# A change to a kernel

A Trainium2 kernel in raw Bass. Each change is traced through the code before it is run; then its result is given, and at the end why.

## The inputs

From the reference program:

~~~python
D_MODEL = 2048
BATCH = 1
SEQ = 256
DEPTH = 1
CHUNK = 64
PLE_DIM = 256
DN_HEADS = 16
DN_HEAD_DIM = 128
DN_WIDTH = DN_HEADS * DN_HEAD_DIM
SHORT_CONV = 4
CONV_CH = D_MODEL
CONV_KERNEL = 31
N_BRANCHES = 2
EPS = 1e-6
IN_SIZES = (3 * DN_WIDTH,
            DN_WIDTH,
            DN_HEADS,
            DN_HEADS,
            2 * CONV_CH,
            CONV_CH,
            N_BRANCHES * D_MODEL)
IN_COLS = sum(IN_SIZES)
N_HEADS = 16
QK_NOPE_DIM = 128
ROPE_DIM = 64
V_HEAD_DIM = 128
Q_LORA_RANK = 512
KV_LORA_RANK = 512
MLA_WIDTH = N_HEADS * V_HEAD_DIM
CONV_WIDTH = D_MODEL
CONV_K = 3
ROPE_THETA = 10000.0
RMS_EPS = 1e-6
BLOCK_Q = 128
IN_SPLIT = [
    Q_LORA_RANK,
    KV_LORA_RANK,
    ROPE_DIM,
    MLA_WIDTH,
    CONV_WIDTH,
    CONV_WIDTH,
    CONV_WIDTH,
    CONV_WIDTH,
    D_MODEL,
    D_MODEL,
]
IN_TOTAL = sum(IN_SPLIT)
_drawn_inputs = setup_inputs
def setup_inputs(seed=0):
    out = dict(first_inputs(seed))
    for name, value in second_inputs(seed + 1).items():
        if name != "x":
            out[name + "_2"] = value
    return out
def setup_inputs(seed=0):
    import zlib
    import numpy as np
    out = dict(_drawn_inputs(seed))
    spreads = {}
    factors = {'b_gate': 8.0,
     'b_dw': 2.892,
     'ln_b': 6.536,
     'pre_norm_g_2': 2.822,
     'q_a_norm_g_2': 8.0,
     'kv_a_norm_g_2': 8.0,
     'post_norm_g_2': 5.432}
    for name, (base, spread) in spreads.items():
        noise = np.random.default_rng([zlib.crc32(name.encode()), seed]).standard_normal(out[name].shape)
        drawn = base * np.exp(spread * noise) if base else spread * noise
        out[name] = __import__('jax').numpy.asarray(drawn.astype(out[name].dtype))
    for name, factor in factors.items():
        out[name] = (out[name] * factor).astype(out[name].dtype)
    return out
~~~

## The kernel

This version passes the check below. Parts that the changes do not touch are left out, as marked.

~~~python
from contextlib import ExitStack
import concourse.bass as bass
from concourse import mybir
ALU = mybir.AluOpType
ACT = mybir.ActivationFunctionType
AX = mybir.AxisListType
F32 = mybir.dt.float32
F32R = mybir.dt.float32r
I32 = mybir.dt.int32
P = 128
TOK = 256
TT = TOK // P
D = 2048
KT = D // P
NB = 512
NJ = D // NB
CT = NB // P
# ... lines 18 to 27 left out
HEADS, DK = 16, 128
# ... lines 29 to 39 left out
TURNS_YA = NJ
TURNS_FC = TURNS_YA + NJ - 1
TURNS_YC = TURNS_FC + 2 * NJ
# ... lines 43 to 77 left out
OP_M, OP_ATTN, OP_Y = 0, NJ, 2 * NJ
# ... lines 79 to 109 left out
        self.kn, self.hn, self.bn = len(halves), sum(n for n, _ in halves), blocks
def plan():
    full = (2, HALF)
    order = [
# ... lines 114 to 132 left out
        ("YC", 1, [full] * 16, 4),
# ... lines 134 to 147 left out
def at_block(hl, lag):
    return (hl - lag) // 8 - 1 if hl >= 8 + lag and (hl - lag) % 8 == 0 else None
# ... lines 150 to 153 left out
        self.eng, self.sem, self.n = eng, sem, 0
# ... lines 155 to 172 left out
def build_layer(nc, t, out):
    PH, HALVES = plan()
    ctx = ExitStack()
    sems = {}
    def sem(name):
        if name not in sems:
            sems[name] = ctx.enter_context(nc.semaphore(name))
        return sems[name]
# ... lines 181 to 191 left out
    tok = lambda a: a.rearrange("(t p) n -> p t n", p=P)
# ... lines 193 to 200 left out
    with ctx:
# ... lines 202 to 231 left out
        r1h, r1l = sb("r1h", [P, KT, TOK], F32R), sb("r1l", [P, KT, TOK], F32R)
# ... lines 233 to 268 left out
        with ExitStack() as st:
# ... lines 270 to 272 left out
            cy = s1("cy", [P, GH, TOK])
            cth = s1("cth", [P, TT, NB])
            kT, us = s1("kT", [P, GH, TOK]), s1("us", [P, TT, GH, DK])
            ktok, qT = s1("ktok", [P, TT, GH, DK]), s1("qT", [P, GH, TOK])
            kbe, ke = s1("kbe", [P, TT, GH, DK]), s1("ke", [P, TT, GH, DK])
# ... lines 278 to 293 left out
            gy = sb("gy", [P, TT, D], F32, st)
            assert nc.sbuf_base <= arena_at + 4 * 4 * 1024 + 64
        tail_at = delta_at + 2 * KT * TOK * 4
        with ExitStack() as st:
# ... lines 298 to 304 left out
            r2h, r2l = s1("r2h", [P, KT, TOK], F32R), s1("r2l", [P, KT, TOK], F32R)
            gpost, gple = s1("gpost", [P, D]), s1("gple", [P, D])
        ptok = pth[:, 0].rearrange("p (t n) -> p t n", t=TT)
# ... lines 308 to 315 left out
            pT = s1("pT", [P, GH, SCORES])
            ost = s1("ost", [P, TT, GH, VD])
            c3 = s1("c3", [P, CT, TOK])
            krT = s1("krT", [P, TOK])
            mx, nmx, den, rec = [s1(n, [P, TT, GH]) for n in ("mx", "nmx", "den", "rec")]
            assert nc.sbuf_base <= own_end
            s1("pad_f", [P, (tail_at - nc.sbuf_base) // 4])
            cg = s1("cg", [P, TT, NB])
            u2pad = s1("u2pad", [P, CT, TAPS2 - 1 + TOK])
            zs = s1("zs", [P, TT, NB])
            rtmp = s1("rtmp", [P, 2, TT, GH, ROPE // 2])
            wc2 = s1("wc2", [P, CT, TAPS2])
            amask = s1("amask", [P, SCORES])
            assert nc.sbuf_base <= tail_at + 2 * D * 4
        turn_land = pT[:].rearrange("p h n -> p (h n)")[:, 0:TT * NB]
        zsT = zs[:].rearrange("p t n -> p (t n)").rearrange("p (a n) -> p a n", a=CT)
        qa_t, kva_t = kvst[:, :, 0], kvst[:, :, 1]
        with ExitStack() as st:
            s1 = lambda n, shape, dt=F32: sb(n, shape, dt, st)
            thm, thc = s1("thm", [P, TT, D]), s1("thc", [P, TT, D])
            oin = s1("oin", [P, 2, TT, NB])
            thz = s1("thz", [P, TT, NB])
            assert nc.sbuf_base <= own_end
# ... lines 339 to 346 stand in the diff
        landed = [sem(f"raw_landed{i}") for i in range(RAW)]
        hi_ready, lo_ready, w_used = sem("hi_ready"), sem("lo_ready"), sem("w_used")
        acc_free = [sem("acc0_free"), sem("acc1_free")]
        def used(ph, hl, i=0):
            return HL + ph.h0 + hl + 1 + i * ph.hn
        def freed(ph, bl, i=0):
            return 2 * ((ph.b0 + bl) // 2) + 2 + i * ph.bn
        block = ctx.enter_context(nc.Block())
        @block.sync
        def _(sp):
            def load(ph, cl, src, i=0, shape=None):
                k = ph.k0 + cl
                if k >= RAW:
                    last = max(h for h, (c, _, _) in enumerate(HALVES) if c == k - RAW)
                    sp.wait_ge(lo_ready, LO_CREDIT + last + 1 + i * ph.hn)
                elif not isinstance(i, int):
                    sp.wait_ge(lo_ready, LO_CREDIT + 2 * (k - RAW) + 1 + i * ph.hn)
                a, b = shape or (CHUNK_KT, NB)
                dst = raw[:, k % RAW, 0:a * b].rearrange("p (a b) -> p a b", a=a)
                sp.dma_start(dst, src).then_inc(landed[k % RAW], 16)
            def load_block(ph, bl, w, col, i=0, cl=None):
                cl = 4 * bl if cl is None else cl
                for c in range(KT // CHUNK_KT):
                    load(ph, cl + c, w[:, CHUNK_KT * c:CHUNK_KT * (c + 1), bass.ds(col, NB)], i)
            for x in range(TT):
                sp.dma_start(xt[:, x], tok(t["x"][0])[:, x]).then_inc(sem(f"x_landed{x}"), 16)
# ... lines 373 to 430 left out
            for name, w in (("YM", w_o_mla), ("YC", w_o_conv)):
# ... lines 432 to 435 left out
            for x in range(TT):
                for j in range(NJ):
                    js = slice(j * NB, (j + 1) * NB)
                    sp.wait_ge(sem("out_ready"), NJ * x + j + 1)
                    sp.dma_start(tok(out[0])[:, x, js], outst[:, x, js]).then_inc(sem("out_done"), 16)
            sp.wait_ge(sem("out_done"), 16 * TT * NJ)
        @block.gpsimd
        def _(pool):
# ... lines 444 to 450 left out
            def rsqrt(dst, src, scale, ready, value, post=None, half=None, square=None):
# ... lines 452 to 455 left out
                if post is not None:
                    c.link(g.tensor_scalar(dst, dst, post, None, ALU.mult))
                if half is not None:
# ... lines 459 to 462 left out
            pool.dma_start(ba_const[:, 0, :], t["a_log"][0].partition_broadcast(P)).then_inc(sem("small_landed"), 16)
            pool.dma_start(ba_const[:, 1, :], t["dt_bias"][0].partition_broadcast(P)).then_inc(sem("small_landed"), 16)
            pool.dma_start(inv_f[:], t["inv_freq"][0].partition_broadcast(P)).then_inc(sem("small_landed"), 16)
# ... lines 466 to 503 left out
            def turn(src, land, n):
                pool.dma_start(tok(turn_dram), src).then_inc(sem("turn_out"), 16)
                pool.wait_ge(sem("turn_out"), 16 * n)
                for q in range(P // TURN):
                    pool.dma_start(land[q * TURN:(q + 1) * TURN].rearrange("p (m c) -> p m c", c=P),
                                   turn_dram[:, q * P:(q + 1) * P].rearrange("(m t) c -> t m c", t=TURN)).then_inc(sem("turn_landed"), 16)
            def bias(i):
                pool.dma_start(bgt[:, 0, :], t["b_gate"][0, bass.ds(i * NB, NB)].partition_broadcast(P)).then_inc(sem("bias_landed"), 16)
                pool.dma_start(bgt[:, 1, :], t["b_gate"][0, bass.ds(i * NB + D, NB)].partition_broadcast(P)).then_inc(sem("bias_landed"), 16)
# ... lines 513 to 527 left out
            def turn_gate(j):
# ... lines 529 to 531 left out
                turn(sz0[:], u[:].rearrange("p t n -> p (t n)"), j + 1)
# ... lines 533 to 567 left out
            def decay_rows(i):
                heads = bass.ds(i * GH, GH)
                for x in range(TT):
                    pool.dma_start(egc_rep[:, :, x * P:(x + 1) * P], egc_dram[x, heads].partition_broadcast(P)).then_inc(sem("egc_landed"), 16)
# ... lines 572 to 579 left out
            def delta_out(d):
                pool.wait_ge(sem("oT_lo"), 2 * (d + 1))
                for n, tile in ((0, oh), (1, ol)):
                    pool.dma_start(oT_dram[n, bass.ds(d, 1)].rearrange("a p n -> p (a n)"),
                                   tile[:].rearrange("p a b -> p (a b)")).then_inc(sem("oT_out"), 16)
                pool.wait_ge(sem("oT_out"), 32 * (d + 1))
# ... lines 586 to 610 left out
            reload(uT_dram, (r1h, r1l), PH["QKVZ"], NJ - 1, 0)
            columns_k(NJ - 1, False)
            for q in range(1, NJ - 1):
                reload(uT_dram, (r1h, r1l), PH["QKVZ"], NJ - 1, q)
            delta_out(NJ - 2)
            reload(uT_dram, (r1h, r1l), PH["QKVZ"], NJ - 1, NJ - 1)
            def load_gate(kind, j, n):
                src = gate_dram[kind, bass.ds(j, 1)].rearrange("a p n -> p (a n)")
                pool.dma_start(gth[n].rearrange("p t n -> p (t n)"), src).then_inc(sem(f"tile_landed{n}"), 16)
            pool.wait_ge(sem("gate_out"), 16 * 2 * NJ)
            pool.wait_ge(sem("qk_done"), NJ)
            load_gate(1, 0, 0)
            pool.wait_ge(sem("k_scaled"), NJ)
            load_gate(1, 1, 1)
            for j in range(2, NJ):
                pool.wait_ge(sem("gy_ready"), j - 1)
                load_gate(1, j, j % 2)
            pool.wait_ge(sem("gy_ready"), NJ - 1)
            load_gate(0, 0, 0)
            reload(oT_dram, (r1h, r1l), PH["YB"], 0, 0)
            delta_norm(3)
            reload(oT_dram, (r1h, r1l), PH["YB"], 0, 1)
            reload(oT_dram, (r1h, r1l), PH["YB"], 0, 2)
            delta_out(3)
            reload(oT_dram, (r1h, r1l), PH["YB"], 0, 3)
            pool.wait_ge(sem("gy_ready"), NJ)
            load_gate(0, 1, 1)
            for j in range(NJ - 1):
                pool.wait_ge(sem("m_ready"), OP_M + j + 1)
# ... lines 640 to 649 stand in the diff
                    pool.wait_ge(sem("op_ready"), j - 1)
                pool.dma_start(xres[:, j % 2], tok(t["x"][0])[:, :, j * NB:(j + 1) * NB]).then_inc(sem(f"tile_landed{j % 2}"), 16)
                if j == 1:
                    rsqrt(stat[:, 6:8], stat[:, 4:6], 1.0 / D, sem("square_ready"), SQ_MIX)
            rsqrt(stat[:, 10:11], stat[:, 8:9], 0.25 / D, sem("square_ready"), SQ_PLE)
            rsqrt(stat[:, 11:12], stat[:, 9:10], 0.25 / D, sem("square_ready"), SQ_PLE1)
            pool.wait_ge(sem("op_ready"), OP_H2 - OP_X1 + NJ)
            pool.dma_start(tok(x2_dram), mix[:]).then_inc(sem("once_landed"), 16)
            rsqrt(stat[:, 14:16], stat[:, 12:14], 1.0 / D, sem("square_ready"), SQ_X2, half=stat[:, 40:42], square=stat[:, 42:44])
            c.link(g.memset(amask[:], 0.0))
            for at in (0, 2 * P):
                m = amask[:, at:at + P]
                c.link(g.affine_select(out=m, in_=m, compare_op=ALU.is_ge, fill=-1e30, base=0, pattern=[[-1, P]], channel_multiplier=1))
            pool.sem_inc(sem("mask_ready"), 1)
            rsqrt(stat[:, 48:50], stat[:, 44:46], 1.0 / LORA, acc_free[0], freed(PH["QA"], 0))
            rsqrt(stat[:, 50:52], stat[:, 46:48], 1.0 / LORA, acc_free[1], freed(PH["KVA"], 0))
            pool.sem_inc(sem("ost_free"), 1)
            pool.sem_inc(sem("ct_free"), 1)
            c.restart()
            for i in range(NJ):
                pool.wait_ge(sem("ost_ready"), i + 1)
                c.step()
                pool.dma_start(o_dram[bass.ds(i, 1)].rearrange("a p n -> p (a n)"), ost[:].rearrange("p t h d -> p (t h d)")).then_inc(sem("o_out"), 16)
                pool.wait_ge(sem("o_out"), i * 16 + 16)
                pool.sem_inc(sem("ost_free"), 1)
                pool.wait_ge(acc_free[1], freed(PH["FC"], 5, i))
                turn(cg[:], turn_land, 2 * i + 1 + TURNS_FC)
                pool.wait_ge(acc_free[1], freed(PH["FC"], 7, i))
                turn(zs[:], turn_land, 2 * i + 2 + TURNS_FC)
                pool.wait_ge(sem("c_lo"), i + 1)
                c.step()
                for n, r in enumerate((r1h, r1l)):
# ... lines 682 to 686 left out
            for j in range(NJ):
                if j >= 2:
                    pool.wait_ge(sem("m_tr"), MTR_ATTN + j - 1)
                pool.dma_start(oin[:, j % 2].rearrange("p t n -> p (t n)"), o_dram[j]).then_inc(sem(f"tile_landed{j % 2}"), 16)
            pool.dma_start(gpost2[:], t["post_norm_g_2"].partition_broadcast(P)).then_inc(sem("gains_landed"), 16)
            pool.wait_ge(sem("cT_out"), 32 * NJ)
            for q in range(NJ):
                reload(cT_dram, (r2h, r2l), PH["FZ"], 0, q)
            for j in range(NJ - 1):
                pool.wait_ge(sem("m_ready"), OP_Y + j + 1)
                turn(thz[:], oin[:, 0].rearrange("p t n -> p (t n)"), TURNS_YC + j + 1)
            pool.wait_ge(sem("m_ready"), OP_Y + NJ)
            pool.dma_start(x2r[:], tok(x2_dram)).then_inc(sem("once_landed"), 16)
# ... lines 700 to 702 left out
        def _(act):
# ... lines 704 to 714 left out
            def sig(ins, name, value):
                ins.then_inc(sem(name), 1)
                act.wait_ge(sem(name), value)
# ... lines 718 to 726 left out
            def x_hi(m):
                stationary_hi(r1h, 2 * m, m % 4, [pc[:, 2 * m + q, R_GPRE:R_GPRE + 1] for q in range(2)],
# ... lines 729 to 760 left out
            def half_tanh(dst, s, done, name=None, half=lambda n: 0.5):
                act.wait_ge(w_used, done)
                for n in range(TT):
                    ins = A(dst[:, n], acc[:, s, n], ACT.Tanh, scale=half(n))
                    if name is None:
# ... lines 766 to 833 left out
            def z_steps(hl):
                if at_block(hl, 0) is not None:
# ... lines 836 to 847 left out
            def own(ph, hl, i, first):
                for n, (evac, _, pad, (_, conv_end), silu, back) in enumerate(OWN_FIRST if first else OWN):
                    if hl == back + 1 and n < 2:
# ... lines 851 to 856 left out
                        squares = cy[:].rearrange("p h n -> p (h n)")
# ... lines 858 to 863 left out
                for n, (evac, _, pad, (_, conv_end), silu, back) in enumerate(OWN_FIRST if first else OWN):
# ... lines 865 to 877 left out
                    if hl == silu and n < 2:
# ... lines 879 to 881 left out
                        sig(A(cth[:].rearrange("p t n -> p (t n)"), cy[:].rearrange("p h n -> p (h n)"), ACT.Tanh, scale=0.5),
                            "cth_ready", i * 3 + (n + 1))
            def first_taps(hl):
                for n, (_, _, _, (conv, _), _, _) in enumerate(OWN_FIRST):
                    if hl == conv - 1 and n < 2:
# ... lines 887 to 889 left out
                        for h in range(GH):
                            ins = A(cy[:, h], cpad[:, h, 0:TOK], ACT.Copy, scale=wq4[:, n, h, 0:1])
# ... lines 892 to 898 left out
            def delta(hl, dv):
# ... lines 900 to 902 left out
                if hl == 9:
                    act.wait_ge(sem("conv4_done"), dv(3, 4))
                    sig(A(cth[:].rearrange("p t n -> p (t n)"), cy[:].rearrange("p h n -> p (h n)"), ACT.Tanh, scale=0.5),
# ... lines 906 to 918 left out
                if hl == 16:
                    for x in range(TT):
                        act.wait_ge(sem("uw_done"), dv(4, x + 1))
                        sig(nc.scalar.copy(us[:, x].rearrange("p h d -> p (h d)"), X[:, x]), "u_ready", dv(2, x + 1))
# ... lines 923 to 999 left out
                for hl in range(ph.hn):
                    ahead(ph, hl, i)
                    delta(hl, dv)
                    own(ph, hl, i, False)
                z_tanh(ph, i)
                c.restart()
            dv = lambda per, n: (NJ - 1) * per + n
            ph = PH["YB"]
            for hl in range(ph.hn):
                ahead(ph, hl)
                delta(hl, dv)
            def transposed_hi(banks, dst, tr, tr_value, name, value, scale):
                act.wait_ge(sem(tr), tr_value)
                for q in range(2):
                    sig(A(dst(q), X[:, banks[q]].rearrange("p (a b) -> p a b", a=2), ACT.Copy, scale=scale), name, value - 1 + q)
            def merged_hi(dst, j, base, tr):
                transposed_hi((0, 1), lambda q: dst[:, CT * j + 2 * q:CT * j + 2 * q + 2],
                              "m_tr", tr, "m_hi", 2 * (base + j) + 2, 0.5)
            def turned_hi(dst, tile, j, base, turn):
                act.wait_ge(sem("m_turned"), turn)
                for q in range(2):
                    sig(A(dst[:, CT * j + 2 * q:CT * j + 2 * q + 2], tile[:, 2 * q:2 * q + 2], ACT.Copy, scale=0.5), "m_hi", 2 * (base + j) + q + 1)
# ... lines 1022 to 1029 stand in the diff
                for x in range(TT):
                    c.link(A(dst(x), acc[:, s, x], ACT.Copy, scale=scale(x)))
                for x in range(TT):
                    A(scratch(x), dst(x), ACT.Square, accum_out=ssq(x)).then_inc(acc_free[s], 1)
                act.wait_ge(acc_free[s], freed(ph, bl, i))
            act.wait_ge(sem("small_done"), SMALL_P)
            sig(nc.scalar.copy(pTh[:].rearrange("p a b -> p (a b)"), X[:, 2]), "p_hi", 1)
            ph = PH["MIX"]
            def mix_block(j):
                evac_square(lambda x: mix[:, x, j * NB:(j + 1) * NB], lambda x: stat[:, 16 + NJ * x + j:17 + NJ * x + j],
                            lambda x: e[:, x, 0:NB], ph, j, 0)
# ... lines 1041 to 1046 stand in the diff
            mix_block(NJ - 1)
            def stationary_block(dst, j, base, scale=lambda kt: 1.0):
                act.wait_ge(sem("op_tr"), base - OP_X1 + j + 1)
                bank0 = op_bank(base, j)
                for q in range(2):
                    for a in range(2):
                        kt = CT * j + 2 * q + a
                        ins = A(dst[:, kt], X[:, bank0 + q, a * TOK:(a + 1) * TOK], ACT.Copy, scale=scale(kt))
                        if a == 0:
                            c.inc(ins)
                    sig(ins, "op_hi", 2 * (base + j) + q + 1)
            def projected(n):
                act.wait_ge(w_used, used(PH["PLEP"], 2 * n + 1))
                for x in range(TT):
                    c.inc(nc.scalar.copy(e[:, x, (2 * n + 1) * NB:(2 * n + 2) * NB], X[:, op_bank(OP_X1, n) + x]))
                c.wait()
                for x in range(TT):
                    nc.scalar.copy(e[:, x, 2 * n * NB:(2 * n + 1) * NB], acc[:, n, x]).then_inc(acc_free[n], 1)
            ph = PH["PLEP"]
            for hl in range(ph.hn):
                ahead(ph, hl)
                if hl == 1:
                    projected(0)
                if hl == 3:
                    stationary_block(r1h, 0, OP_X1)
# ... lines 1072 to 1081 left out
            for hl in range(ph.hn):
                if hl < ph.hn - 1:
                    ahead(ph, hl)
                if hl in (0, 1, 3):
                    stationary_block(r1h, (hl + 3) // 2, OP_X1)
                if at_block(hl, 0) is not None:
                    ple_gate(at_block(hl, 0))
                if at_block(hl, 1) is not None:
# ... lines 1090 to 1103 left out
            def first_hi(x):
# ... lines 1105 to 1108 left out
                for kt in range(CT):
                    cols = slice(x * P, (x + 1) * P)
                    ins = A(r2h[:, kt, cols], X[:, kt // 2, kt % 2 * TOK + x * P:kt % 2 * TOK + (x + 1) * P], ACT.Copy, scale=pc[:, kt, R_GPRE2:R_GPRE2 + 1])
# ... lines 1112 to 1126 left out
            for hl in range(PH["QA"].hn):
                ahead(PH["QA"], hl)
                if hl in (0, 2, 3):
                    stationary_block(r2h, max(1, hl), OP_H2, gain2)
# ... lines 1131 to 1136 left out
            act.wait_ge(sem("once_landed"), LANDED_X2_OUT)
# ... lines 1138 to 1140 left out
            for hl in range(PH["KVA"].hn):
                ahead(PH["KVA"], hl)
                if hl == 4:
                    stationary_block(r1h, 0, OP_LAT, gain)
# ... lines 1145 to 1155 left out
            def conv_branch_hi(i):
                act.wait_ge(sem("c_ready"), i + 1)
                act.wait_ge(sem("ct_free"), i + 1)
                sig(nc.scalar.copy(r1h[:, 2 * CT:3 * CT].rearrange("p a b -> p (a b)"), c3[:].rearrange("p a b -> p (a b)")), "c_hi", i + 1)
            for i in range(ph.iters):
                for hl in range(ph.hn):
                    ahead(ph, hl, i)
                    if hl == 3 and i == 0:
                        stationary_block(r1h, 1, OP_LAT, gain)
# ... lines 1165 to 1199 left out
                    if hl == 7 and i == 0:
                        conv_branch_hi(NJ - 1)
                    if hl == 8:
                        half_tanh(thm[:, :, bass.ds(i * NB, NB)], 0, used(ph, 7, i), half=half_rstd2)
                half_tanh(thc[:, :, bass.ds(i * NB, NB)], 1, used(ph, 15, i), half=half_rstd2)
            def z_tanh2(j):
                if j:
                    act.wait_ge(acc_free[1 - j % 2], freed(PH["FZ"], j - 1))
                act.wait_ge(sem("ct_free"), NJ + 1)
                half_tanh(thz, j % 2, used(PH["FZ"], 8 * j + 7), "tanh_ready", half_rstd2)
            def heads_steps(hl):
                if at_block(hl, 0) is not None:
                    z_tanh2(at_block(hl, 0))
                if at_block(hl, 3) is not None:
                    merged_hi(r1h, at_block(hl, 3), OP_ATTN, MTR_ATTN + at_block(hl, 3) + 1)
            ph = PH["FZ"]
            for hl in range(ph.hn):
                ahead(ph, hl)
                heads_steps(hl)
            for hl in range(PH["YM"].hn):
                ahead(PH["YM"], hl)
                if hl < 4:
                    heads_steps(ph.hn + hl)
# ... lines 1223 to 1230 stand in the diff
                            lambda x: thz[:, x], ph, j, 0)
# ... lines 1232 to 1237 stand in the diff
            for x in range(TT):
                js = slice((NJ - 1) * NB, NJ * NB)
                if x == 0:
                    act.wait_ge(sem("out_tile0"), 1)
                else:
                    act.wait_ge(w_used, used(ph, ph.hn - 1))
                c.link(nc.scalar.copy(outst[:, x, js], acc[:, 1, x]))
                A(thz[:, x], outst[:, x, js], ACT.Square, accum_out=stat[:, 51 + NJ * (x + 1):52 + NJ * (x + 1)]).then_inc(acc_free[1], 1)
        @block.vector
        def _(dve):
            c = Chain(dve, sem("dve_order"))
            V = nc.vector
            TC2 = TT * GH
            def sig(ins, name, value):
                ins.then_inc(sem(name), 1)
                dve.wait_ge(sem(name), value)
            def split(h, i=0, hn=0):
                if h >= len(HALVES):
                    return
                k, x, n = HALVES[h]
                dve.wait_ge(hi_ready, h + 1 + i * hn)
                V.tensor_tensor(w_lo[:, h % HL, 0:n], raw[:, k % RAW, x * HALF:x * HALF + n],
                                w_hi[:, h % HL, 0:n].bitcast(F32), ALU.subtract).then_inc(lo_ready, 1)
# ... lines 1261 to 1269 left out
            def turned(dst, land, n):
                dve.wait_ge(sem("turn_landed"), TURN_LANDED * n)
                return V.transpose(dst.rearrange("p a (m t) -> p m a t", t=TURN), land.rearrange("p (m a t) -> p m a t", a=CT, t=TURN))
# ... lines 1273 to 1331 left out
            def x_lo(m):
                sig(stationary_lo(r1h, r1l, 2 * m, X[:, m % 4], lambda kt: pc[:, kt, R_GPRE:R_GPRE + 1], "op_hi", 2 * OP_HT + m + 1), "op_lo", 2 * OP_HT + m + 1)
# ... lines 1334 to 1370 left out
            def glu(ph, bl, i, sg_free, value):
                dve.wait_ge(acc_free[0], sg_free)
                if value is not None:
# ... lines 1374 to 1460 left out
            def gate_turned(j):
                sig(turned(szT[:, j * CT:(j + 1) * CT], u[:].rearrange("p t n -> p (t n)"), j + 1), "szT_ready", j + 1)
            for hl in range(ph.hn):
                ahead(ph, hl)
                if at_block(hl, 1) is not None:
                    z_gate(at_block(hl, 1))
                if at_block(hl, 7) is not None:
# ... lines 1468 to 1476 left out
            def short_conv(hl, n, conv, conv_end, value, tap0):
# ... lines 1478 to 1482 left out
                for k, h in steps[len(steps) * (hl - conv) // m:len(steps) * (hl - conv + 1) // m]:
                    c.wait(GH - 1)
                    win, w = cpad[:, h, k:k + TOK], wq4[:, n, h, k:k + 1]
                    if k == 0:
                        c.inc(V.tensor_scalar(cy[:, h], win, w, None, ALU.mult))
                    else:
                        c.inc(V.scalar_tensor_tensor(cy[:, h], win, w, cy[:, h], ALU.mult, ALU.add))
# ... lines 1490 to 1492 left out
            def own(ph, hl, i, tap0=0):
# ... lines 1494 to 1500 left out
                for n, (_, _, _, (conv, conv_end), silu, back) in enumerate(OWN_FIRST if tap0 else OWN):
                    if conv <= hl <= conv_end and n < 2:
                        short_conv(hl, n, conv, conv_end, i * 3 + (n + 1), tap0)
                    if hl == silu and n < 2:
                        dve.wait_ge(sem("cth_ready"), i * 3 + (n + 1))
                        sig(V.scalar_tensor_tensor(flat((qT, kT)[n]), flat(cth), 1.0, flat(cy), ALU.add, ALU.mult), "s_ready", i * 2 + (n + 1))
                    if hl == back + 2 and n < 2:
                        dve.wait_ge(sem("tok_ready"), i * 2 + (n + 1))
                        sig(V.tensor_reduce(col(8 + n), cy[:].rearrange("p a n -> p (a n)").rearrange("p (m d) -> p m d", d=DK), AX.X, ALU.add),
# ... lines 1510 to 1516 left out
            def delta(hl, dv):
                if hl == 14:
                    dve.wait_ge(sem("egc_landed"), dv(32, 32))
                    sig(V.tensor_tensor(flat(qdT), flat(qT), flat(egc_rep), ALU.mult), "qdT_ready", dv(1, 1))
                if hl == 2:
                    dve.wait_ge(sem("cols_ready"), dv(1, 1))
                    c.inc(V.tensor_tensor(th(kbe), th(ktok), over(col(4), DK), ALU.mult))
# ... lines 1524 to 1537 left out
                for l in range(LEVELS):
# ... lines 1539 to 1545 left out
                    if hl == 7 + 2 * l:
# ... lines 1547 to 1550 left out
                        if l == LEVELS - 1:
                            for r in CHUNK_ROWS:
# ... lines 1553 to 1555 left out
                                if r is CHUNK_ROWS[0]:
# ... lines 1557 to 1564 left out
                def v_silu(x):
# ... lines 1566 to 1568 left out
                    sig(V.scalar_tensor_tensor(v, v, 1.0, cy[:, :, at], ALU.add, ALU.mult), "v_ready", dv(2, x + 1))
                if hl in (10, 11):
                    v_silu(hl - 10)
                for n in range(NCH):
                    x, (rows, out_rows) = n // 2, scan_rows(n)
                    if hl == 17 + 2 * n and n:
                        dve.wait_ge(sem("scan_done"), dv(SCAN, 2 * n))
                        for h in (0, GH // 2):
                            v = us[rows, x, h:h + GH // 2].rearrange("p h d -> p (h d)")
# ... lines 1578 to 1656 left out
                gated(lambda x: gy[:, x, j * NB:(j + 1) * NB], lambda x: gth[j % 2][:, x],
                      j % 2, used(ph, 8 * j + 7), freed(ph, j))
                dve.sem_inc(sem("gy_ready"), 1)
            for hl in range(ph.hn):
                ahead(ph, hl)
                delta(hl, dv)
                if hl in (12, 16, 24):
                    branch_b((hl - 8) // 8)
            branch_b(NJ - 1)
            def merge(j):
                dve.wait_ge(sem(f"tile_landed{j % 2}"), 16 * (j // 2) + 48)
                gated(lambda x: mtmp[:, x], lambda x: gth[j % 2][:, x], j % 2,
                      used(PH["YA"], 8 * j + 7), freed(PH["YA"], j))
                sig(V.tensor_tensor(mtmp, mtmp, gy[:, :, j * NB:(j + 1) * NB], ALU.add), "m_ready", OP_M + j + 1)
            def merged_lo(hi, lo, j, base):
                for q in range(2):
                    dve.wait_ge(sem("m_hi"), 2 * (base + j) + q + 1)
                    kt = slice(CT * j + 2 * q, CT * j + 2 * q + 2)
                    sig(V.scalar_tensor_tensor(lo[:, kt], X[:, q].rearrange("p (a b) -> p a b", a=2), 0.5,
                                               hi[:, kt].bitcast(F32), ALU.mult, ALU.subtract), "m_lo", 2 * (base + j) + q + 1)
            def turned_lo(hi, lo, tile, j, base):
                for q in range(2):
                    dve.wait_ge(sem("m_hi"), 2 * (base + j) + q + 1)
# ... lines 1680 to 1695 stand in the diff
            def mix_gain(j):
                js = slice(j * NB, (j + 1) * NB)
                dve.wait_ge(acc_free[j % 2], freed(PH["MIX"], j))
                c.link(V.tensor_tensor(mix[:, :, js], mix[:, :, js], rep(gpost[:, js], TT), ALU.mult))
            dve.wait_ge(sem("gains_landed"), 32)
            for hl in range(ph.hn):
                ahead(ph, hl)
                if hl == 4:
# ... lines 1704 to 1710 stand in the diff
            squares = lambda k: stat[:, k:k + TT * NJ].rearrange("p (t j) -> p t j", t=TT)
            dve.wait_ge(acc_free[1], freed(ph, NJ - 1))
            sig(V.tensor_reduce(stat[:, 4:6], squares(16), AX.X, ALU.add), "square_ready", SQ_MIX)
            mix_gain(NJ - 1)
            def lo_block(hi, lo, j, gain, base):
                for q in range(2):
                    sig(stationary_lo(hi, lo, CT * j + 2 * q, X[:, op_bank(base, j) + q], gain, "op_hi", 2 * (base + j) + q + 1),
                        "op_lo", 2 * (base + j) + q + 1)
            def residual(j):
                js = slice(j * NB, (j + 1) * NB)
                dve.wait_ge(sem(f"tile_landed{j % 2}"), 64 + 16 * (j // 2 + 1))
                c.inc(V.scalar_tensor_tensor(mix[:, 0, js], mix[:, 0, js], stat[:, 6:7], xres[:, j % 2, 0], ALU.mult, ALU.add))
                sig(V.scalar_tensor_tensor(mix[:, 1, js], mix[:, 1, js], stat[:, 7:8], xres[:, j % 2, 1], ALU.mult, ALU.add), "op_ready", j + 1)
            def x1_lo(j):
                lo_block(r1h, r1l, j, lambda kt: 1.0, OP_X1)
            ph = PH["PLEP"]
            for hl in range(ph.hn):
                ahead(ph, hl)
                if hl == 1:
                    dve.wait_ge(sem("rstd_ready"), RSTD_MIX)
                    residual(0)
                if hl == 2:
                    residual(1)
# ... lines 1734 to 1744 left out
            def ple_gain(j):
                js = slice(j * NB, (j + 1) * NB)
                c.link(V.tensor_tensor(gained(j), e[:, :, js], rep(gple[:, js], TT), ALU.mult))
            for hl in range(ph.hn):
# ... lines 1749 to 1754 left out
                if at_block(hl, 1) is not None:
                    ple(at_block(hl, 1))
                if at_block(hl, 2) is not None:
# ... lines 1758 to 1768 left out
            def last_gain(x):
                c.link(V.tensor_tensor(xres[:, 0, x], e[:, x, last], gple[:, last], ALU.mult))
# ... lines 1771 to 1779 left out
            def first_lo(x):
                for kt in range(CT):
# ... lines 1782 to 1787 left out
                    ins = V.scalar_tensor_tensor(r2l[:, kt, cols], X[:, kt // 2, kt % 2 * TOK + x * P:kt % 2 * TOK + (x + 1) * P],
                                                 pc[:, kt, R_GPRE2:R_GPRE2 + 1], r2h[:, kt, cols].bitcast(F32), ALU.mult, ALU.subtract)
# ... lines 1790 to 1795 left out
            def h2_lo(j):
                lo_block(r2h, r2l, j, lambda kt: pc[:, kt, R_GPRE2:R_GPRE2 + 1], OP_H2)
# ... lines 1798 to 1837 left out
            dve.wait_ge(sem("once_landed"), LANDED_X2_OUT)
            dve.wait_ge(w_used, used(PH["KR"], 0))
            sig(V.tensor_copy(krT[0:ROPE], X[0:ROPE, 3, 0:TOK]), "once_ready", ONCE_KR)
            for hl in range(PH["KVA"].hn):
# ... lines 1842 to 1855 left out
                if hl == 4:
                    lo_block(r1h, r1l, 0, gain, OP_LAT)
# ... lines 1858 to 1861 left out
            def conv_branch(i):
                c.link(turned(zsT, turn_land, 2 * i + 2 + TURNS_FC))
                c.link(V.scalar_tensor_tensor(flat(c3), flat(zsT), 0.5, flat(c3), ALU.mult, ALU.mult))
                dve.sem_inc(sem("c_ready"), 1)
            def conv_branch_lo(i):
                dve.wait_ge(sem("c_hi"), i + 1)
                sig(V.tensor_tensor(r1l[:, 2 * CT:3 * CT], c3[:], r1h[:, 2 * CT:3 * CT].bitcast(F32), ALU.subtract), "c_lo", i + 1)
            for i in range(ph.iters):
                for hl in range(ph.hn):
# ... lines 1871 to 1873 left out
                    if hl == 3 and i == 0:
                        lo_block(r1h, r1l, 1, gain, OP_LAT)
# ... lines 1876 to 1911 left out
                    if hl == 30:
                        c.link(turned(u2pad[:, :, TAPS2 - 1:], turn_land, 2 * i + 1 + TURNS_FC))
# ... lines 1914 to 1937 left out
            def attn_gate(j):
                dve.wait_ge(sem("tanh_ready"), TANH_ZM + j + 1)
                dve.wait_ge(sem(f"tile_landed{j % 2}"), 16 * (j // 2) + 112)
                gated(lambda x: thz[:, x], lambda x: thz[:, x], j % 2, used(PH["FZ"], 8 * j + 7), freed(PH["FZ"], j))
                c.inc(V.scalar_tensor_tensor(oin[:, j % 2, 0], thz[:, 0], rstd2(0), oin[:, j % 2, 0], ALU.mult, ALU.mult))
                sig(V.scalar_tensor_tensor(oin[:, j % 2, 1], thz[:, 1], rstd2(1), oin[:, j % 2, 1], ALU.mult, ALU.mult), "m_ready", OP_ATTN + j + 1)
            def heads_steps(hl):
                if at_block(hl, 1) is not None:
                    attn_gate(at_block(hl, 1))
                if at_block(hl, 3) is not None:
                    merged_lo(r1h, r1l, at_block(hl, 3), OP_ATTN)
            for hl in range(PH["FZ"].hn):
                ahead(PH["FZ"], hl)
                heads_steps(hl)
            def gated_attn(j):
                js = slice(j * NB, (j + 1) * NB)
                gated(lambda x: thm[:, x, js], lambda x: thm[:, x, js], j % 2, used(PH["YM"], 8 * j + 7), freed(PH["YM"], j))
            def merge2(j):
                js = slice(j * NB, (j + 1) * NB)
                gated(lambda x: thz[:, x], lambda x: thc[:, x, js], j % 2, used(PH["YC"], 8 * j + 7), freed(PH["YC"], j))
                sig(V.tensor_tensor(thz[:], thz[:], thm[:, :, js], ALU.add), "m_ready", OP_Y + j + 1)
            for hl in range(PH["YM"].hn):
                ahead(PH["YM"], hl)
                if hl < 4:
                    heads_steps(PH["FZ"].hn + hl)
                if at_block(hl, 0) is not None:
                    gated_attn(at_block(hl, 0))
            for hl in range(PH["YC"].hn):
                ahead(PH["YC"], hl)
                if hl == 0:
# ... lines 1968 to 1978 stand in the diff
                dve.wait_ge(acc_free[j % 2], freed(PH["OUT"], j))
                c.link(V.tensor_tensor(outst[:, :, js], outst[:, :, js], rep(gpost2[:, js], TT), ALU.mult))
            dve.wait_ge(sem("gains_landed"), 48)
            for hl in range(ph.hn):
                ahead(ph, hl)
                if at_block(hl, 1) is not None:
# ... lines 1985 to 1991 stand in the diff
                dve.wait_ge(acc_free[1], freed(ph, NJ - 1) - (TT - 1) + x)
                sig(V.tensor_reduce(stat[:, 60 + x:61 + x], squares(52)[:, x:x + 1], AX.X, ALU.add), "square_ready", SQ_OUT + x)
                c.link(V.tensor_tensor(outst[:, x, js], outst[:, x, js], gpost2[:, js], ALU.mult))
            def finished(x, j):
                js = slice(j * NB, (j + 1) * NB)
                sig(V.scalar_tensor_tensor(outst[:, x, js], outst[:, x, js], stat[:, 62 + x:63 + x], x2r[:, x, js], ALU.mult, ALU.add),
                    "out_ready", NJ * x + j + 1)
            last_gain(0)
            dve.wait_ge(sem("rstd_ready"), RSTD_OUT)
            dve.wait_ge(sem("once_landed"), LANDED_X2)
            for j in range(2):
                finished(0, j)
            last_gain(1)
            for j in range(2, NJ):
                finished(0, j)
            dve.wait_ge(sem("rstd_ready"), RSTD_OUT1)
            for j in range(NJ):
                finished(1, j)
        @block.tensor
        def _(pe):
            T = nc.tensor
            r1, r2 = (r1h, r1l), (r2h, r2l)
            def gemm(ph, hl, i, ops, kt0, bl, start, stop, n=NB, off=0, kts=2):
# ... lines 2015 to 2146 left out
            def own(ph, hl, i):
                for n, (_, to_channels, _, _, _, back) in enumerate(OWN if i else OWN_FIRST):
# ... lines 2149 to 2153 left out
                    if hl == back and n < 2:
                        pe.wait_ge(sem("s_ready"), i * 2 + (n + 1))
                        for x in range(TT):
                            for h in range(GH):
                                ins = T.transpose(X[:, 2 + x, h * DK:(h + 1) * DK], (qT, kT)[n][:, h, x * P:(x + 1) * P], ident[:])
# ... lines 2159 to 2175 left out
            def delta(hl, dv, i=None):
# ... lines 2177 to 2179 left out
                if hl == 1:
# ... lines 2181 to 2185 left out
                    per_chunk(1, columns_of(kT), columns_of(qT)).then_inc(sem("qk_done"), 1)
# ... lines 2187 to 2189 left out
                for l in range(LEVELS):
# ... lines 2191 to 2201 left out
                    if hl == 6 + 2 * l:
# ... lines 2203 to 2205 left out
                        else:
                            per_chunk(0, rows_of(xs), rows_of(uinv))
                            if hl == 10 and i is not None:
# ... lines 2209 to 2220 left out
                if hl == 15:
# ... lines 2222 to 2229 left out
                    for m, (x, h) in enumerate(PAIRS):
                        for n, r in enumerate(CHUNK_ROWS):
                            ins = T.matmul(X[:, 2 + n, m * SEQ_CHUNK:(m + 1) * SEQ_CHUNK], kbe[r, x, h], uinv[r, x, h], start=True, stop=True)
                            if (x, h) == PAIRS[-1]:
                                ins.then_inc(sem("uw_done"), 1)
                for n in range(NCH):
# ... lines 2236 to 2242 left out
                    if hl == 17 + 2 * n:
# ... lines 2244 to 2252 left out
                        for h in TURNS:
                            ins = T.matmul(X[out_rows[h], 1, hs[h]], qkT[rows, x, h], us[rows, x, h],
                                           start=n == 0 and h % (GH // 2) == 0, stop=(h + 1) % (GH // 2) == 0)
                        ins.then_inc(sem("o_done"), 1)
                        if n < NCH - 1:
                            for h in range(GH):
                                ins = T.matmul(X[:, 0, hs[h]], ke[rows, x, h], us[rows, x, h], start=True, stop=True)
# ... lines 2260 to 2310 left out
            pe.wait_ge(sem("once_landed"), LANDED_P)
            for a in range(PLE // P):
                for x in range(TT):
                    ins = T.transpose(X[:, 2, a * TOK + x * P:a * TOK + (x + 1) * P], ptok[:, x, a * P:(a + 1) * P], ident[:])
            ins.then_inc(sem("small_done"), 1)
            ph = PH["MIX"]
            for hl in range(ph.hn):
                if hl < 8:
                    pe.wait_ge(sem("m_lo"), 2 * OP_M + hl + 1)
                model_half(ph, hl, 0, r2)
                if hl == 1:
                    merged_tr(mtmp, NJ - 1, OP_M)
# ... lines 2323 to 2466 left out
            def heads_tr(hl):
                j = at_block(hl, 2)
                if j is not None:
                    merged_tr(oin[:, j % 2], j, OP_ATTN)
# ... lines 2471 to 2481 left out
            ph = PH["YC"]
# ... lines 2483 to 2487 left out
            for hl in range(ph.hn - 2):
                if hl < 8:
                    pe.wait_ge(sem("m_lo"), 2 * OP_Y + hl + 1)
                model_half(ph, hl, 0, r1)
                if hl == 1:
                    merged_tr(thz, NJ - 1, OP_Y)
# ... lines 2494 to 2498 left out
_INS = ["x", "p", "g_pre", "w_in", "b_gate", "w_conv_qkv", "a_log", "dt_bias", "g_dn_out", "w_dw", "b_dw", "ln_g", "ln_b",
        "w_br_a", "w_br_b", "w_out", "g_post", "w_ple_gate", "w_ple_proj", "g_ple", "positions_2", "pre_norm_g_2", "w_in_2",
# ... lines 2501 to 2522 left out
~~~

## The check

Each version is built for the chip and then run in the instruction-level simulator with its race detector on. The run must end, and the outputs must be finite and agree with the reference within bounds. A version can fail by a data race, a semaphore race, a deadlock, NaN or inf, wrong values, a read of memory that it has not written, or a refusal by the build. The simulator fills memory that was never written with NaN and refuses most reads of bytes that still belong to an earlier tile.

## Change 1, to the kernel above

~~~diff
--- before.py
+++ after.py
@@ -339,8 +339,8 @@
         outst, x2r, gpost2 = thm, thc, gpost
         gth = [kT[:].rearrange("p h n -> p (h n)").rearrange("p (t n) -> p t n", t=TT), ktok[:].rearrange("p t h d -> p t (h d)")]
         mtmp = kbe[:].rearrange("p t h d -> p t (h d)")
-        mtmpT = kbe[:].rearrange("p t h d -> p (t h d)").rearrange("p (a n) -> p a n", a=CT)
-        thzT = thz[:].rearrange("p t n -> p (t n)").rearrange("p (a n) -> p a n", a=CT)
+        mtmpT = cy[:]
+        yT = oin[:, 1].rearrange("p t n -> p (t n)").rearrange("p (a n) -> p a n", a=CT)
         us_land = us[:].rearrange("p t h d -> p (t h d)")
         acc = ctx.enter_context(nc.psum_tensor("acc", [P, 2, TT, NB], F32))
         X = ctx.enter_context(nc.psum_tensor("aux", [P, 4, NB], F32))
@@ -640,10 +640,11 @@
                 if j + 2 < NJ:
                     load_gate(0, j + 2, j % 2)
                 turn(mtmp, us_land, TURNS_YA + j + 1)
-            pool.wait_ge(sem("oT_out"), 32 * NJ)
-            pool.dma_start(ptok, tok(t["p"][0, 0])).then_inc(sem("once_landed"), 16)
-            pool.dma_start(gpost[:], t["g_post"][0].partition_broadcast(P)).then_inc(sem("gains_landed"), 16)
-            pool.dma_start(gple[:], t["g_ple"][0].partition_broadcast(P)).then_inc(sem("gains_landed"), 16)
+                if j == 0:
+                    pool.wait_ge(sem("oT_out"), 32 * NJ)
+                    pool.dma_start(ptok, tok(t["p"][0, 0])).then_inc(sem("once_landed"), 16)
+                    pool.dma_start(gpost[:], t["g_post"][0].partition_broadcast(P)).then_inc(sem("gains_landed"), 16)
+                    pool.dma_start(gple[:], t["g_ple"][0].partition_broadcast(P)).then_inc(sem("gains_landed"), 16)
             pool.wait_ge(sem("m_tr"), MTR_YA + 1)
             for j in range(NJ):
                 if j >= 2:
@@ -1022,8 +1023,8 @@
             ph = PH["YA"]
             for hl in range(ph.hn):
                 ahead(ph, hl)
-                if at_block(hl, 6) is not None:
-                    turned_hi(r2h, mtmpT, at_block(hl, 6), OP_M, at_block(hl, 6) + 1)
+                if at_block(hl, 7) is not None and hl < ph.hn - 1:
+                    turned_hi(r2h, mtmpT, at_block(hl, 7), OP_M, at_block(hl, 7) + 1)
             def evac_square(dst, ssq, scratch, ph, bl, i, scale=lambda x: 1.0):
                 s = (ph.b0 + bl) % 2
                 act.wait_ge(w_used, used(ph, 8 * bl + 7, i))
@@ -1041,6 +1042,7 @@
             for hl in range(ph.hn):
                 ahead(ph, hl)
                 if hl == 2:
+                    turned_hi(r2h, mtmpT, NJ - 2, OP_M, NJ - 1)
                     merged_hi(r2h, NJ - 1, OP_M, MTR_YA + 1)
                 if at_block(hl, 0) is not None:
                     mix_block(at_block(hl, 0))
@@ -1223,8 +1225,8 @@
             ph = PH["YC"]
             for hl in range(ph.hn):
                 ahead(ph, hl)
-                if at_block(hl, 6) is not None:
-                    turned_hi(r1h, thzT, at_block(hl, 6), OP_Y, NJ - 1 + at_block(hl, 6) + 1)
+                if at_block(hl, 7) is not None and hl < ph.hn - 1:
+                    turned_hi(r1h, yT, at_block(hl, 7), OP_Y, NJ - 1 + at_block(hl, 7) + 1)
             ph = PH["OUT"]
             def out_block(j):
                 evac_square(lambda x: outst[:, x, j * NB:(j + 1) * NB], lambda x: stat[:, 52 + NJ * x + j:53 + NJ * x + j],
@@ -1232,6 +1234,7 @@
             for hl in range(ph.hn):
                 ahead(ph, hl)
                 if hl == 2:
+                    turned_hi(r1h, yT, NJ - 2, OP_Y, 2 * (NJ - 1))
                     merged_hi(r1h, NJ - 1, OP_Y, MTR_Y + 1)
                 if at_block(hl, 0) is not None:
                     out_block(at_block(hl, 0))
@@ -1680,16 +1683,18 @@
                     kt = slice(CT * j + 2 * q, CT * j + 2 * q + 2)
                     sig(V.scalar_tensor_tensor(lo[:, kt], tile[:, 2 * q:2 * q + 2], 0.5,
                                                hi[:, kt].bitcast(F32), ALU.mult, ALU.subtract), "m_lo", 2 * (base + j) + q + 1)
+            def merged_turned(tile, land, turns, j, before):
+                sig(turned(tile, land, turns + j + 1), "m_turned", before + j + 1)
             ph = PH["YA"]
             for hl in range(ph.hn):
                 ahead(ph, hl)
                 if at_block(hl, 0) is not None:
                     merge(at_block(hl, 0))
-                if at_block(hl, 6) is not None:
-                    j = at_block(hl, 6)
-                    sig(turned(mtmpT, us_land, TURNS_YA + j + 1), "m_turned", j + 1)
-                if at_block(hl, 7) is not None:
-                    turned_lo(r2h, r2l, mtmpT, at_block(hl, 7), OP_M)
+                if at_block(hl, 7) is not None and hl < ph.hn - 1:
+                    merged_turned(mtmpT, us_land, TURNS_YA, at_block(hl, 7), 0)
+                if at_block(hl, 9) is not None:
+                    turned_lo(r2h, r2l, mtmpT, at_block(hl, 9), OP_M)
+            dve.wait_ge(sem("turn_out"), 16 * (TURNS_YA + NJ - 1))
             dve.wait_ge(sem("p_hi"), 1)
             sig(V.tensor_tensor(flat(pTl), X[:, 2], flat(pTh).bitcast(F32), ALU.subtract), "once_ready", ONCE_P_LO)
             ph = PH["MIX"]
@@ -1704,7 +1709,10 @@
                     c.link(V.tensor_scalar(gple[:], gple[:], 0.5, None, ALU.mult))
                 if hl == 0:
                     merge(NJ - 1)
+                if hl == 1:
+                    merged_turned(mtmpT, us_land, TURNS_YA, NJ - 2, 0)
                 if hl == 2:
+                    turned_lo(r2h, r2l, mtmpT, NJ - 2, OP_M)
                     merged_lo(r2h, r2l, NJ - 1, OP_M)
                 if at_block(hl, 1) is not None:
                     mix_gain(at_block(hl, 1))
@@ -1968,11 +1976,11 @@
                     gated_attn(NJ - 1)
                 if at_block(hl, 0) is not None:
                     merge2(at_block(hl, 0))
-                if at_block(hl, 6) is not None:
-                    j = at_block(hl, 6)
-                    sig(turned(thzT, oin[:, 0].rearrange("p t n -> p (t n)"), TURNS_YC + j + 1), "m_turned", NJ - 1 + j + 1)
-                if at_block(hl, 7) is not None:
-                    turned_lo(r1h, r1l, thzT, at_block(hl, 7), OP_Y)
+                if at_block(hl, 7) is not None and hl < PH["YC"].hn - 1:
+                    merged_turned(yT, oin[:, 0].rearrange("p t n -> p (t n)"), TURNS_YC, at_block(hl, 7), NJ - 1)
+                if at_block(hl, 9) is not None:
+                    turned_lo(r1h, r1l, yT, at_block(hl, 9), OP_Y)
+            dve.wait_ge(sem("turn_out"), 16 * (TURNS_YC + NJ - 1))
             ph = PH["OUT"]
             def out_gain(j):
                 js = slice(j * NB, (j + 1) * NB)
@@ -1985,7 +1993,10 @@
                     out_gain(at_block(hl, 1))
                 if hl == 0:
                     merge2(NJ - 1)
+                if hl == 1:
+                    merged_turned(yT, oin[:, 0].rearrange("p t n -> p (t n)"), TURNS_YC, NJ - 2, NJ - 1)
                 if hl == 2:
+                    turned_lo(r1h, r1l, yT, NJ - 2, OP_Y)
                     merged_lo(r1h, r1l, NJ - 1, OP_Y)
             def last_gain(x):
                 js = slice((NJ - 1) * NB, NJ * NB)
~~~

### Trace

1. Hunks in order.
   - `mtmpT` moves from `kbe` to `cy`. `thzT` (over `thz`) becomes `yT` over `oin[:, 1]`.
   - Pool: the `oT_out` wait and the `ptok`, `gpost`, `gple` loads move into trip j=0 of the YA turn loop.
   - ACT YA: `turned_hi` goes from lag 6 to lag 7 with `hl < ph.hn - 1`. MIX hl 2 gains `turned_hi(NJ-2)`.
   - ACT YC and OUT: the same, with `yT`.
   - DVE YA: `merged_turned` at lag 7, `turned_lo` at lag 9, then a `turn_out` wait. MIX hl 1 gains the last turn and hl 2 the last lo.
   - DVE YC and OUT: the same.

2. Shapes. `cy` is [P, GH, TOK] = [P, 4, 256], and `turned` wants [P, CT=4, 256]. `oin[:, 1]` is [P, 2, 512], viewed as [P, 4, 256]. Both are F32 in SBUF, 4 KiB per partition. A Vector transpose in 32-wide blocks reads `us` or `oin[:, 0]` as before. The operands are legal and nothing new is allocated.

3. Trips. `at_block(hl, lag)` is 0 at hl = 8 + lag. YC has 16 chunks of two halves, so hn = 32; YA is taken alike with NJ = 4 blocks of 8. Merges stand at hl 8, 16, 24. Turned: 15 → j 0, 23 → j 1, 31 excluded. Lo: 17 → 0, 25 → 1. Block 2 turns at MIX hl 1 and gets its lo at hl 2. All three blocks are covered once on each engine, with `m_turned` 1, 2, 3 and `m_lo` 1..6, then 7..8 from `merged_lo`.

4. Can merge(j+1) overwrite `mtmp` while turn j's DMA still reads it? For j=0, `turned` at hl 15 waits `turn_landed`, and pool issues the landings only after `turn_out`; merge(1) is at hl 16. For j=1 the pair is 23 and 24. For j=2 the turn is no longer consumed before merge(3) at MIX hl 0. The added `dve.wait_ge(sem("turn_out"), 16 * (TURNS_YA + NJ - 1))` stands before it. Pool's n for j=2 is TURNS_YA + 3, the same value, so the source read is complete.

5. Can turn j+1 overwrite `turn_dram` or `us_land` while turn j is still landing or being read? Pool waits `m_ready` OP_M+j+1 first. `m_ready` 2 comes from merge(1) at hl 16, after `turned(0)` at 15 both waited for the landing and waited for its own signal. `m_ready` 3 comes at hl 24, after `turned(1)` at 23. The next users of `turn_dram` are the FC turns, long after MIX.

6. Reuse of `mtmpT`. `turned(1)` at hl 23 overwrites `cy`. Its readers for block 0 are ACT `turned_hi` (hl 15) and DVE `turned_lo` (hl 17), and the latter waits `m_hi` 1 and 2, which ACT signals on completion. Likewise lo(1) at 25 precedes `turned(2)` at MIX hl 1. ACT reads after `m_turned`. Ordered on both sides.

7. Is `cy` still in use by the delta work? Its printed last users are the conv tanh and `v_silu` at hl 9 to 11 of `delta`, whose last run is in YB. The first new write follows merge(0), which waits for PE's use of YA half 7. ACT's tanh read is consumed through `cth_ready` by DVE. The old values are dead.

8. Deadlock in MIX. PE waits `m_lo` hl+1 for hl < 8, so hl 4 needs 5. DVE gives 5 at its MIX hl 2. DVE hl 2 needs ACT's `m_hi` 5, from ACT hl 2, which needs `m_turned` 3 from DVE hl 1. DVE hl 1 needs pool's third turn, which needs only `m_ready` 3. `merged_lo` needs `m_tr` from PE hl 1, which needs merge(3) at DVE hl 0. PE reaches hl 3 with `m_lo` 4, given at YA hl 25. The body of `ahead` is left out; if it waits for a slot used by half hl or earlier, PE can supply that through half 3. No cycle appears in the printed lines.

9. `p_hi`. DVE waits `turn_out`, then `p_hi`. ACT gives `p_hi` after its YA loop on `small_done`, which PE gives after `LANDED_P`. Pool now issues `ptok` at j=0, earlier than before, so this chain only shortens. The order of the `once_landed` increments on pool is unchanged.

10. Early `gpost`, `gple`. They follow `r2h`/`r2l`, and `tail_at = delta_at + 2 * KT * TOK * 4` puts them just past the 32 KiB that `r2h` and `r2l` take, over earlier scratch. `r2h` is itself written during YA, and a contiguous `r2` pair cannot cover the live `kT`, `us`, `ktok`, `kbe`, which supports this reading. At j=0 pool has seen `m_ready` 1 (DVE past all of YB, PE past YA half 7) and `oT_out` 32·NJ, which covers the DMAs out of `oh`, `ol`. The scratch is dead. `ptok` lies in `pth`, whose declaration is left out. The previous load already preceded merge(3) by no more than `m_ready` 3, so it avoided `ktok`, `kbe` and `us`; an overlap with `kT` cannot be excluded by the printed lines, nor is one shown.

11. Does `xres` or `mix` cover `cy` or `us` while block 2 is still turning? Pool loads `xres` after `m_tr` MTR_YA+1, which PE may give while DVE is at MIX hl 1 or 2. The declaration of `xres` is left out. A wait on `m_tr` rather than `m_ready` fits an overlap with `mtmp`, that is `kbe`, which is several tiles away from `cy` and not next to `us`. `mix` and `e` are first written by ACT at hl 8 after PE half 7, which needs `m_lo` 8, so every read of `cy` is over. `pTh` and `pTl` are also undeclared in print. This is the residual risk.

12. The YC side. `oin[:, 1]` was last read by `merged_tr(oin[:, 1], 3, OP_ATTN)`, whose result `merged_lo` consumed in YM; the first new write is at YC hl 15. The landing stays in `oin[:, 0]`, a separate half. merge2(3) at OUT hl 0 overwrites `thz` after the `turn_out` wait with TURNS_YC + 3, pool's last n. ACT's last wait is 2·(NJ−1) = 6, and `merged_turned` gives 3 + 2 + 1 = 6. `x2r` over `thc` loads after `m_ready` OP_Y+NJ, when `thc` is read. ACT's scratch `thz` is written at OUT hl 8, after PE half 7 and hence after `m_lo` for all blocks.

13. X banks. `turned_hi` and `turned_lo` touch only SBUF, so moving them beside `merged_hi` adds no PSUM access.

14. Weighing. Counts, waits and reuse close. The riskiest new access is merge(3) writing `mtmp` with turn 2 not yet consumed, closed by the added `turn_out` wait. What stays open is the unseen placement of `xres`, `pth` and `pTh` against `cy`, `us` and `kT`; a race there would be the first failure. The forecast is a pass.

Verdict before the run: it passes the check (chance of passing: 79 in 100).

### Result

The version read memory that it had not written, or went out of bounds.

~~~text
RuntimeError: Attempt to read data for sbuf tensor gy (id: 94) accessed memory that's potentially conflicting with
  - cy (line 182, 
~~~

## Trying a fix

The message says that a read of `gy` (id 94) touches bytes now held by `cy`; 182 is where `cy` was made, and the rest is cut. `gy` is 16 KiB, and its assert bounds it by `arena_at + 4 * 4 * 1024 + 64`, so it is laid over earlier scratch that likely includes `cy`. `branch_b` fills `gy` in YB from hl 12, after the last `cy` use at hl 11. `merge(j)` reads its block at YA hl 8, 16, 24 and MIX hl 0. The new `mtmpT = cy[:]` makes `turned` write at hl 15, inside that life; step 7 asked only whether the old `cy` values were dead. `cth` stands next to `cy`, so it likely shares the fault. The repair needs 4 KiB outside `gy`. `qT` has the shape and type, its last printed read is at YB hl 14, and it lies between `ktok` and `kbe`. The turn that moved into MIX also passes the `m_tr` wait before `xres`, so that load waits for `m_lo` 6 too.

~~~diff
--- before.py
+++ after.py
@@ -340,5 +340,5 @@
         gth = [kT[:].rearrange("p h n -> p (h n)").rearrange("p (t n) -> p t n", t=TT), ktok[:].rearrange("p t h d -> p t (h d)")]
         mtmp = kbe[:].rearrange("p t h d -> p t (h d)")
-        mtmpT = cy[:]
+        mtmpT = qT[:]
         yT = oin[:, 1].rearrange("p t n -> p (t n)").rearrange("p (a n) -> p a n", a=CT)
         us_land = us[:].rearrange("p t h d -> p (t h d)")
@@ -647,4 +647,5 @@
                     pool.dma_start(gple[:], t["g_ple"][0].partition_broadcast(P)).then_inc(sem("gains_landed"), 16)
             pool.wait_ge(sem("m_tr"), MTR_YA + 1)
+            pool.wait_ge(sem("m_lo"), 2 * (OP_M + NJ - 1))
             for j in range(NJ):
                 if j >= 2:
~~~

`qT` is the same 4 KiB shape and is not one of the tiles that `gy` can cover while `kT` and `us` are live. The added wait needs six `m_lo` increments, given by MIX hl 2 without any `xres` data, so no cycle is visible. What remains is an unseen owner of the `qT` bytes, such as `pth` or `pTh`, and the earlier loads at j = 0. A pass is likelier than not. Chance of passing: 70 in 100.

The patched version passed the check.

The run confirms that `qT` is free of the `gy` conflict and that nothing else stops the check; the patched version was not run on a chip. The new `mtmpT` cures the fault and keeps the later turns. The `m_lo` wait, a guess at where `xres` lies, was not tested alone and is unproven: it may order more than needed. It gives up starting the `xres` loads before the sixth `m_lo`. The printed lines show no other place to mend.

## Why change 1 failed

The rule comes from the message and the check: bytes that another tensor has since written may not be read as `gy`. The message does not name the trip; `merge(1)`, on the same engine as the turn for j=0, is likely the first such read. Before the change, `mtmpT` lay over `kbe`, and the printed lines wrote nothing to `cy` during YA.

A chip would very likely be harmed. One block of `gy` is 2 KiB per token tile and `cy` is 4 KiB. If `cy` lies wholly inside `gy`, it hits some block j ≥ 1 that is still to be added, and the sum is wrong.

The trace in hindsight. Step 7 asked too little. Its "The old values are dead." is not contradicted by the printed lines, but it does not make the bytes free: the step never asked which other live tensor shares them. Steps 10 and 11 did ask about overlays, but only for `gpost`, `gple`, `ptok`, `xres`, `mix`, `e`, `pTh` and `pTl`; `gy` is tested in no step. Step 14 then wrote "Counts, waits and reuse close"; the reuse of `cy` did not close.

The printed code showed the danger. `cy` and `cth` stand directly before `kT`. `kT` is a gate landing (`gth`) while `gy` is live, so `gy` has to avoid it. With the size in the assertion, that points to the tiles ahead of `kT`, `cy` among them.

The counts in steps 3 to 6 (hl 15, 23, 17, 25; `m_turned` 3; `m_lo` 6) hold on recount. They order accesses by name and say nothing of the alias. The access that step 14 ranked riskiest was closed correctly. Of the placements it left open, that of `xres` got a wait in the patched version, whose need no run shows.

To carry over. When a change gives a scratch tile a new role in hand-laid SBUF, list every tensor declared over the same bytes, by size and base assertion, and find the last read of each. A tile whose own values are dead may lie under a live one.
